# A change to a kernel

A Trainium2 kernel in raw Bass. Each change is traced through the code before it is run; then its result is given, and at the end why.

## The inputs

From the reference program:

~~~python
D_MODEL = 1024
BATCH = 1
SEQ = 256
DEPTH = 1
RNN_WIDTH = 512
RNN_BLOCKS = 8
RNN_BLOCK = RNN_WIDTH // RNN_BLOCKS
RNN_CONV = 4
RG_C = 8.0
NSA_HEADS = 8
NSA_KV_HEADS = 2
HEAD_DIM = 64
NSA_GROUP = NSA_HEADS // NSA_KV_HEADS
NSA_WIDTH = NSA_HEADS * HEAD_DIM
KV_WIDTH = NSA_KV_HEADS * HEAD_DIM
N_NSA_BRANCHES = 3
CMP_LEN = 32
CMP_STRIDE = 16
CMP_HIDDEN = 128
SEL_LEN = 64
SEL_TOPK = 16
WINDOW = 512
Q_BLOCK = 128
SC_WIDTH = 512
SC_CONV = 3
N_MIXERS = 3
N_GROUPS = 4
EXPERTS_PER_GROUP = 8
N_EXPERTS = N_GROUPS * EXPERTS_PER_GROUP
EXPERT_HIDDEN = 256
TOPK_IN_GROUP = 2
IN_SPLITS = (RNN_WIDTH, RNN_WIDTH, NSA_WIDTH) + (KV_WIDTH,) * 6 + (NSA_HEADS * N_NSA_BRANCHES,) + (SC_WIDTH,) * 3 + (N_MIXERS * D_MODEL,)
IN_WIDTH = sum(IN_SPLITS)
RMS_EPS = 1e-6
NEG_INF = -1e30
FORCE_SCORE = 1e6
kernel_name = 'hybrid_rglru_nsa_shortconv_hmoe'
~~~

The reference program's inputs, by name, type and shape:

~~~text
x: float32 [1, 256, 1024]
mix_norm: float32 [1, 1024]
w_in: float32 [1, 1024, 6936]
rnn_conv_w: float32 [1, 4, 512]
rnn_conv_b: float32 [1, 512]
rg_wa: float32 [1, 8, 64, 64]
rg_ba: float32 [1, 8, 64]
rg_wx: float32 [1, 8, 64, 64]
rg_bx: float32 [1, 8, 64]
rg_lambda: float32 [1, 512]
cmp_pe: float32 [1, 2, 32, 64]
cmp_w1: float32 [1, 2, 2048, 128]
cmp_b1: float32 [1, 2, 128]
cmp_w2: float32 [1, 2, 128, 64]
cmp_b2: float32 [1, 2, 64]
q_norm: float32 [1, 64]
k_norm: float32 [1, 3, 64]
sc_conv_w: float32 [1, 3, 512]
w_rnn_out: float32 [1, 512, 1024]
w_nsa_out: float32 [1, 512, 1024]
w_sc_out: float32 [1, 512, 1024]
w_out: float32 [1, 1024, 1024]
ffn_norm: float32 [1, 1024]
router_group_w: float32 [1, 1024, 4]
router_group_b: float32 [1, 4]
router_expert_w: float32 [1, 1024, 32]
router_expert_b: float32 [1, 32]
exp_w_gate: float32 [1, 32, 1024, 256]
exp_w_up: float32 [1, 32, 1024, 256]
exp_w_down: float32 [1, 32, 256, 1024]
~~~

## The kernel

This version passes the check below. Parts that the changes do not touch are left out, as marked.

~~~python
from contextlib import ExitStack
import numpy as np
import concourse.bass as bass
from concourse import mybir
fp32 = mybir.dt.float32
f32r = mybir.dt.float32r
i32 = mybir.dt.int32
ALU = mybir.AluOpType
ACT = mybir.ActivationFunctionType
AX = mybir.AxisListType
P = 128
S, D = 256, 1024
TT = S // P
KD = D // P
W4 = 512
CT = W4 // P
HD = 64
HEADS, GROUPS = 8, 2
HG = HEADS // GROUPS
NCMP, CL, CS = 15, 32, 16
LP = CL // 2
RNN_TAPS, SC_TAPS = 4, 3
NEG = -1e30
EPS = 1e-6
E, EG = 32, 4
NG = E // EG
F = 256
SLOTS = 32
MAXR = S // SLOTS
RING = 3
NLOAD = 6
NDOUBLE = 3
SLOT = 4096
CB = 512
C_RX, C_RY, C_Q, C_KC, C_KSL, C_KWN, C_SB, C_SC, C_SH, C_MG = (
    0, 512, 1024, 1536, 1792, 2048, 2328, 2840, 3352, 3864)
KVA = C_KWN - C_KC
KVB = C_SB - C_KWN
BR = (0, 2, 1)
LOADS = (["q", "kva", "kvb", "rx", "cmp", "ry", "sb", "sc", "sh"]
         + [f"{x}{b}" for b in BR for x in ("ga", "gb", "w")] + ["wo0", "wo1"])
LI = {n: i for i, n in enumerate(LOADS)}
UNITS = [(0, 0), (1, 0), (0, 1), (1, 1)]
def fills_of_unit(u):
    tt = UNITS[u][1]
    return [f"pt{u}_{br}{sb}" for br in range(2) for sb in range(tt + 1)] + [f"ptc{u}", f"o{u}"]
FILLS = ([f"xT{i}" for i in range(4)] + ["q0", "q1", "kva0", "kva1", "kvb0", "kvb1", "kc", "vc", "par", "rx0", "rx1",
# ... lines 48 to 54 left out
FI = {n: i for i, n in enumerate(FILLS)}
SPLIT = ["q", "kva", "kvb", "rx", "ry", "sb", "sc", "sh", "ga0", "gb0", "ga2", "gb2", "ga1", "gb1", "wo0", "wo1"]
SI = {n: 2 * i for i, n in enumerate(SPLIT)}
KH = KD // 2
MADE = {n: (f"{n}0", f"{n}1") for n in SPLIT[:8]}
MADE.update({n: (f"{n}_0", f"{n}_1") for n in SPLIT[8:14]})
MADE.update(wo0=("wo0", "wo1"), wo1=("wo2", "wo3"))
LAST_USE = {"cmp": "hid", **{f"w{b}": f"p{b}_3" for b in BR}}
# ... lines 63 to 67 left out
NROWS = _at
KR = 36
def trunk(nc, x, mix_norm, w_in, rnn_conv_w, rnn_conv_b, rg_wa, rg_ba, rg_wx, rg_bx, rg_lambda,
# ... lines 71 to 75 left out
    with ctx:
        def sb(name, shape, dt=fp32):
            return ctx.enter_context(nc.sbuf_tensor(name, shape, dt))
        def sem(name):
            return ctx.enter_context(nc.semaphore(name))
        ring = sb("ring", [P, RING, SLOT])
        split = ExitStack()
        with split:
            def sb_split(name, shape):
                return split.enter_context(nc.sbuf_tensor(name, shape, f32r))
# ... lines 86 to 105 left out
        b2 = sb("b2", [NCMP, 2, HD])
        rw = sb("rw", [P, KD, KR])
        rb = sb("rb", [P, KR])
        small = sb("small", [P, P])
# ... lines 110 to 114 left out
        def part(area, at, shape):
            n = int(np.prod(shape))
            v = area[:, at:at + n]
            names = "abcd"[:len(shape)]
            return v.rearrange(f"p ({' '.join(names)}) -> p {' '.join(names)}", **dict(zip(names, shape)))
        CTS = CT * S
# ... lines 121 to 158 left out
        x1 = part(a_sc, 0, (TT, D))
        x2T = gate[:].rearrange("p a n -> p (a n)").rearrange("p (k s) -> p k s", k=KD)
        xg = yT[:, 1].rearrange("p c s -> p (c s)").rearrange("p (k s) -> p k s", k=KD)
        o_sb = yT[:, 2].rearrange("p c s -> p (c s)")
        posx = part(a_att, 2 * SLOT, (TT, MAXR * E + EG))
        combx = part(a_att, 2 * SLOT + 640, (TT, MAXR * E + EG))
        hot = part(a_moe, 0, (TT, EG, SLOTS))
        hotw = part(a_moe, 256, (TT, EG, SLOTS))
        hotT = part(a_moe, 512, (TT, P))
        hs = part(a_moe, 768, (F,))
        h = part(a_moe, 1024, (F,))
        hT = part(a_moe, 1280, (2, P))
        lg = part(a_rnn, SLOT, (TT, KR))
        rt = part(a_rnn, SLOT + 80, (12, TT, E))
        rs = part(a_rnn, SLOT + 860, (12, TT))
        psum = ctx.enter_context(nc.psum_tensor("psum", [P, 8, 512], fp32))
        def bank(n):
            return psum[:, FI[n] % 4, :]
        def bank3(n, a, b):
            return bank(n)[:, 0:a * b].rearrange("p (a b) -> p a b", a=a)
        s_ps = [psum[:, b:b + 2, :].rearrange("p a (h s) -> p h a s", h=2) for b in (4, 6)]
        y_ps = psum[:, 0:4, :]
        xo = psum[:, 4:6, :]
        h_ps = psum[:, 6, :]
        t_ps = psum[:, 7, :]
        slot_full = [sem(f"slot_full{i}") for i in range(RING)]
        even_full = [sem(f"even_full{i}") for i in range(NLOAD)]
        odd_full = [sem(f"odd_full{i}") for i in range(NDOUBLE)]
        hi_ready, lo_ready, half_used, xh_ready = map(sem, ("hi_ready", "lo_ready", "half_used", "xh_ready"))
        bank_full = sem("bank_full")
        bank_free = [sem(f"bank_free{i}") for i in range(4)]
        x_loaded = [sem(f"x_loaded{t}") for t in range(TT)]
        gain_loaded, rows_loaded, small_loaded, x_again = map(sem, (
            "gain_loaded", "rows_loaded", "small_loaded", "x_again"))
        ident_ready, consts, pads = sem("ident_ready"), sem("consts"), sem("pads")
        dve_chain, act_chain, pool_chain = sem("dve_chain"), sem("act_chain"), sem("pool_chain")
        x_squares, x_mean, x_root, x_normed = map(sem, ("x_squares", "x_mean", "x_root", "x_normed"))
        qk_mean, qk_root, qk_normed = map(sem, ("qk_mean", "qk_root", "qk_normed"))
        lam_ready, lam_exp, lru_scale = map(sem, ("lam_ready", "lam_exp", "lru_scale"))
        u_ready, r_tanh, th_ready, negth_ready, root_ready = map(sem, (
            "u_ready", "r_tanh", "th_ready", "negth_ready", "root_ready"))
        cx_ready, kc_mean, kc_root, kc_normed = map(sem, ("cx_ready", "kc_mean", "kc_root", "kc_normed"))
        sc_shifted, sc_exped, pc_ready = map(sem, ("sc_shifted", "sc_exped", "pc_ready"))
        scores_full, scores_maxed, scores_exped, probs_ready = map(sem, (
            "scores_full", "scores_maxed", "scores_exped", "probs_ready"))
        y_rnn_ready, y_sc_ready, merged_ready = map(sem, ("y_rnn_ready", "y_sc_ready", "merged_ready"))
        x2_squares, x2_mean, x2_root, x2_normed = map(sem, (
            "x2_squares", "x2_mean", "x2_root", "x2_normed"))
        g_shifted, g_exped, m_shifted, m_exped, picks_ready, rounds_ready = map(sem, (
            "g_shifted", "g_exped", "m_shifted", "m_exped", "picks_ready", "rounds_ready"))
        kpair_done, down_done, gather_done, hotT_done, hT_done, scatter_done = map(sem, (
            "kpair_done", "down_done", "gather_done", "hotT_done", "hT_done", "scatter_done"))
        hot_ready, hotw_ready, silu_done, h_ready, hT_copied, hotT_copied = map(sem, (
            "hot_ready", "hotw_ready", "silu_done", "h_ready", "hT_copied", "hotT_copied"))
        xg_act, xg_dve, o_act, o_dve, y_ready, stored = map(sem, (
            "xg_act", "xg_dve", "o_act", "o_dve", "y_ready", "stored"))
        def copies(name):
            return 2 if name in ("cmp",) else 1
        def slot_count(name):
            i = LI[name]
            return 16 * sum(copies(LOADS[j]) for j in range(i % RING, i + 1, RING))
        def place(j, odd_group):
            return (odd[j][:, :], odd_full[j]) if odd_group and j < NDOUBLE else (even[j], even_full[j])
        def loaded(eng, name):
            eng.wait_ge(slot_full[LI[name] % RING], slot_count(name))
        def slot(name):
            return ring[:, LI[name] % RING, :]
        def full(eng, name):
            eng.wait_ge(bank_full, FI[name] + 1)
        def freed(ins, name):
            ins.then_inc(bank_free[FI[name] % 4], 1)
        def used(eng, name):
            if name in SI:
                eng.wait_ge(lo_ready, SI[name] + 2)
            else:
                full(eng, LAST_USE[name])
        def half_free(eng, n):
            if n >= 2:
                name, hf = SPLIT[(n - 2) // 2], n % 2
                if hf:
                    full(eng, MADE[name][1])
                else:
                    eng.wait_ge(half_used, (n - 2) // 2 + 1)
        def half_of(n):
            name, hf = SPLIT[n // 2], n % 2
            w = KH * {"kvb": KVB}.get(name, CB)
            return slot(name)[:, hf * w:(hf + 1) * w], w
        def bc(ap, shape):
            return ap.to_broadcast(shape)
        block = ctx.enter_context(nc.Block())
        wg_v = exp_w_gate[0].rearrange("(g e) (p k) f -> g p e (k f)", e=EG, p=P)
        wu_v = exp_w_up[0].rearrange("(g e) (p k) f -> g p e (k f)", e=EG, p=P)
        wd_v = exp_w_down[0].rearrange("(g e) (p c) n -> g p e c n", e=EG, p=P)
        win_v = w_in[0].rearrange("(k p) n -> p k n", p=P)
        @block.sync
        def _(sp):
            def columns(name, c0, n):
                dst = slot(name)[:, 0:KD * n].rearrange("p (k n) -> p k n", k=KD)
                sp.dma_start(dst, win_v[:, :, c0:c0 + n]).then_inc(slot_full[LI[name] % RING], 16)
            def whole(name, w):
                dst = slot(name)[:, :].rearrange("p (k n) -> p k n", k=CT)
                sp.dma_start(dst, w[0].rearrange("(k p) n -> p k n", p=P)).then_inc(slot_full[LI[name] % RING], 16)
            def experts(g, j, odd_group=False):
                dst, is_full = place(j, odd_group)
                if j < 4:
                    dst = dst.rearrange("p (m e n) -> p m e n", m=2, e=EG)
                    for m, w in enumerate((wg_v, wu_v)):
                        src = w[g][:, :, j * 2 * F:(j + 1) * 2 * F] if isinstance(g, int) else \
                            w[bass.ds(g, 1), :, :, j * 2 * F:(j + 1) * 2 * F].rearrange("g p e n -> p (g e) n")
                        sp.dma_start(dst[:, m], src).then_inc(is_full, 16)
                else:
                    dst = dst.rearrange("p (e c n) -> p e c n", e=EG, c=2)
                    for c in range(2):
                        lo = (j - 4) * CB
                        src = wd_v[g][:, :, c, lo:lo + CB] if isinstance(g, int) else \
                            wd_v[bass.ds(g, 1), :, :, c, lo:lo + CB].rearrange("g p e n -> p (g e) n")
                        sp.dma_start(dst[:, :, c, :], src).then_inc(is_full, 16)
            for t in range(TT):
                sp.dma_start(tok[:, t, :], x[0, t * P:(t + 1) * P, :]).then_inc(x_loaded[t], 16)
            for i, name in enumerate(LOADS):
                if name == "ga1":
                    full(sp, "p0_3")
                    experts(0, 2)
                elif name == "w1":
                    full(sp, "o3")
                    experts(0, 0)
# ... lines 285 to 287 left out
                if name == "q":
                    columns(name, C_Q, CB)
                elif name == "kva":
                    columns(name, C_KC, KVA)
                elif name == "kvb":
                    columns(name, C_KWN, KVB)
                elif name == "cmp":
                    for kv in range(2):
                        dst = slot(name)[:, kv * LP * P:(kv + 1) * LP * P].rearrange("p (l n) -> p l n", l=LP)
                        sp.dma_start(dst, cmp_w1[0, kv].rearrange("(l p) n -> p l n", p=P)
                                     ).then_inc(slot_full[i % RING], 16)
                elif name in ("rx", "ry", "sb", "sc", "sh"):
                    columns(name, dict(rx=C_RX, ry=C_RY, sb=C_SB, sc=C_SC, sh=C_SH)[name], CB)
                elif name[0] == "g":
                    columns(name, C_MG + int(name[2]) * D + (name[1] == "b") * CB, CB)
                elif name[0:2] == "wo":
                    dst = slot(name)[:, :].rearrange("p (k n) -> p k n", k=KD)
                    sp.dma_start(dst, w_out[0].rearrange("(k p) n -> p k n", p=P)[:, :, int(name[2]) * CB:][:, :, 0:CB]
                                 ).then_inc(slot_full[i % RING], 16)
                else:
                    whole(name, (w_rnn_out, w_nsa_out, w_sc_out)[int(name[1])])
            for j, name in ((3, "w1"), (4, "wo0"), (5, "wo1")):
# ... lines 310 to 312 left out
            for j in range(NDOUBLE):
                experts(1, j, True)
            def reload(g, it, odd_group, js):
                for j in js:
                    if j < NDOUBLE:
                        sp.wait_ge(kpair_done, it * 4 + (j - 7))
                    elif j < 4:
                        sp.wait_ge(kpair_done, it * 4 + (j - 3))
                    else:
                        sp.wait_ge(down_done, it * 2 + (j - 5))
                    experts(g, j, odd_group)
            reload(1, 1, True, range(NDOUBLE, NLOAD))
            with sp.Fori(1, NG // 2) as i:
                for b in range(2):
# ... lines 327 to 335 left out
            for i in range(4):
                sp.wait_ge(y_ready, i + 1)
                t, hf = i // 2, i % 2
                sp.dma_start(out[0, t * P:(t + 1) * P, hf * CB:(hf + 1) * CB], x1[:, t, hf * CB:(hf + 1) * CB]
                             ).then_inc(stored, 16)
            sp.wait_ge(stored, 64)
        @block.gpsimd
        def _(pool):
            g = nc.gpsimd
            n = [0]
            def step(ins):
                n[0] += 1
                ins.then_inc(pool_chain, 1)
            def settle():
                pool.wait_ge(pool_chain, n[0])
# ... lines 351 to 360 left out
            def rows(name, src, c0=0, c1=P):
                r = ROWS[name]
                g.dma_start(prow[r:r + src.shape[0], c0:c1], src).then_inc(rows_loaded, 16)
# ... lines 364 to 382 left out
            step(g.memset(ones[:], 1.0))
            step(g.iota(iot[:], pattern=[[1, SLOTS]], base=0, channel_multiplier=0, allow_small_or_imprecise_dtypes=True))
            step(g.iota(desc[:], pattern=[[-1, E]], base=E, channel_multiplier=0, allow_small_or_imprecise_dtypes=True))
            step(g.iota(thr[:], pattern=[[SLOTS, MAXR]], base=0, channel_multiplier=0, allow_small_or_imprecise_dtypes=True))
            settle()
            g.memset(rxp[:, :, 0:3], 0.0).then_inc(consts, 1)
            step(g.memset(wbd[:], 0.0))
            settle()
            for i, w in enumerate((rg_wa, rg_wx)):
                for hh in range(2):
                    g.dma_start(wbd[hh * HD:(hh + 1) * HD, i, :, hh * HD:(hh + 1) * HD],
                                w[0].rearrange("(c h) i j -> h i c j", h=2)[hh]).then_inc(small_loaded, 16)
            g.dma_start(w2[:], cmp_w2[0].rearrange("v p d -> p v d")).then_inc(small_loaded, 16)
            g.dma_start(b2[:], cmp_b2[0].partition_broadcast(NCMP)).then_inc(small_loaded, 16)
            g.dma_start(rw[:, :, 0:4], router_group_w[0].rearrange("(p k) e -> p k e", p=P)).then_inc(small_loaded, 16)
            g.dma_start(rw[:, :, 4:KR], router_expert_w[0].rearrange("(p k) e -> p k e", p=P)).then_inc(small_loaded, 16)
            g.dma_start(rb[:, 0:4], router_group_b[0].partition_broadcast(P)).then_inc(small_loaded, 16)
            g.dma_start(rb[:, 4:KR], router_expert_b[0].partition_broadcast(P)).then_inc(small_loaded, 16)
            g.memset(zp[:, :, 0:2], 0.0).then_inc(pads, 1)
            g.memset(vbd[:], 0.0).then_inc(pads, 1)
            g.memset(pc[:], 0.0).then_inc(pads, 1)
        N_ROWDMA, N_SMALLDMA = 12, 10
        @block.scalar
        def _(act):
            a = nc.scalar
            act.dma_start(gain[:], mix_norm[0].partition_broadcast(P)).then_inc(gain_loaded, 16)
            done = [0]
            def splits(upto):
                for n in range(done[0], upto):
                    if n % 2 == 0:
                        loaded(act, SPLIT[n // 2])
                    half_free(act, n)
                    src, w = half_of(n)
                    a.copy(wh[:, n % 2, 0:w], src).then_inc(hi_ready, 1)
                done[0] = max(done[0], upto)
            for t in range(TT):
                act.wait_ge(x_loaded[t], 16)
                a.activation(gate[:, 2 * t:2 * t + 2, :].rearrange("p k s -> p (k s)"), tok[:, t, :], ACT.Square,
                             accum_out=small[:, t:t + 1]).then_inc(x_squares, 1)
            act.wait_ge(x_mean, 1)
            a.activation(small[:, 4:6], small[:, 2:4], ACT.Sqrt).then_inc(x_root, 1)
            for i in range(4):
                full(act, f"xT{i}")
                a.copy(xh[:, 4 * (i // 2):4 * (i // 2) + 4, (i % 2) * P:(i % 2 + 1) * P],
                       bank3(f"xT{i}", 4, P)).then_inc(xh_ready, 1)
            splits(3)
            for t in range(TT):
                full(act, f"q{t}")
                freed(a.copy(q_sb[:, t, :], bank(f"q{t}")), f"q{t}")
            splits(5)
            for t in range(TT):
                name = f"kva{t}"
                full(act, name)
                for j in range(2):
                    a.copy(kdup[:, t, :, j, :], bank(name)[:, 0:256].rearrange("p (c d) -> p c d", d=HD))
                freed(a.copy(kvs[:, t, :], bank(name)[:, 256:512]), name)
            splits(7)
            for t in range(TT):
                name = f"kvb{t}"
# ... lines 442 to 444 left out
            splits(8)
            for i, name in enumerate(("kc", "vc")):
                full(act, name)
                freed(a.copy(kcv[:, i], bank3(name, 2, S)), name)
# ... lines 449 to 471 left out
            act.wait_ge(lru_scale, 1)
            for gname, dst, col in (("r", rg, 40), ("i", ig, 44)):
                for i in range(2):
                    name = f"{gname}{i}"
                    full(act, name)
                    for c in range(2):
                        ct = 2 * i + c
                        ins = a.activation(dst[:, ct, :], bank3(name, 2, S)[:, c, :], ACT.Tanh, scale=0.5,
                                           bias=small[:, col + ct:col + ct + 1])
                    freed(ins, name)
            act.wait_ge(bank_free[FI["r1"] % 4], FI["r1"] // 4 + 1)
            splits(13)
            for ct in range(CT):
                ins = a.activation(rg[:, ct, :], rg[:, ct, :], ACT.Tanh, scale=small[:, 48 + ct:49 + ct],
                                   bias=small[:, 48 + ct:49 + ct])
            ins.then_inc(th_ready, 1)
            def exps(n):
                tt = UNITS[n][1]
                w = P * (tt + 1)
                for br in range(2):
                    act.wait_ge(scores_maxed, 2 * n + br + 1)
                    for hh in range(HG):
                        ins = a.activation(s_sb[:, br, hh, 0:w], s_sb[:, br, hh, 0:w], ACT.Exp,
                                           bias=nm[:, br, hh:hh + 1], accum_out=l_sb[:, br, hh:hh + 1])
                    ins.then_inc(scores_exped, 1)
            def turned(n):
                tt = UNITS[n][1]
                for sbk in range(tt + 1):
                    name = f"pt{n}_0{sbk}"
                    full(act, name)
                    freed(a.copy(pT[:, 0, sbk], bank3(name, HG, P)), name)
                full(act, f"ptc{n}")
                freed(a.copy(pTc[:], bank(f"ptc{n}")[:, 0:P]), f"ptc{n}")
            def output(n):
                g, tt = UNITS[n]
                full(act, f"o{n}")
                freed(a.copy(yT[:, 1, 2 * g:2 * g + 2, tt * P:(tt + 1) * P], bank3(f"o{n}", 2, P)), f"o{n}")
            def gates(b, half):
                if b != BR[0]:
                    last = f"p{BR[BR.index(b) - 1]}_{2 * half + 1}"
                    act.wait_ge(bank_free[FI[last] % 4], FI[last] // 4 + 1)
                for t in range(TT):
                    name = f"g{'ab'[half]}{b}_{t}"
                    full(act, name)
                    freed(a.activation(gate[:, 2 * half + t, :], bank(name), ACT.Tanh, scale=0.5), name)
# ... lines 517 to 562 left out
            for i in range(4):
                full(act, f"mT{i}")
                a.mul(xh[:, 4 * (i // 2):4 * (i // 2) + 4, (i % 2) * P:(i % 2 + 1) * P],
                      bank3(f"mT{i}", 4, P), 0.5).then_inc(xh_ready, 1)
            splits(32)
            a.activation(small[:, 92:93], small[:, 4:5], ACT.Sqrt)
# ... lines 569 to 592 left out
                a.copy(hT[:], t_ps[:, 0:2 * P].rearrange("p (c s) -> p c s", c=2)).then_inc(hT_copied, 1)
                act.wait_ge(down_done, it * 2 + 1)
                a.copy(o_sb[:, 0:CB], xo[:, 0, :]).then_inc(o_act, 1)
        @block.vector
        def _(dve):
            v = nc.vector
            n = [0]
            last = [None]
            def do(ins):
                n[0] += 1
                ins.then_inc(dve_chain, 1)
                last[0] = (dve_chain, n[0])
            def signal(ins, s, value):
                ins.then_inc(s, 1)
                last[0] = (s, value)
            def free(ins, name):
                freed(ins, name)
                last[0] = (bank_free[FI[name] % 4], FI[name] // 4 + 1)
            def settle():
                dve.wait_ge(*last[0])
            def chain(ins):
                do(ins)
                settle()
            done = [0]
            def splits(upto):
                for m in range(done[0], upto):
                    dve.wait_ge(hi_ready, m + 1)
                    half_free(dve, m)
                    src, w = half_of(m)
                    signal(v.tensor_tensor(wl[:, m % 2, 0:w], src, wh[:, m % 2, 0:w].bitcast(fp32), ALU.subtract),
                           lo_ready, m + 1)
                done[0] = max(done[0], upto)
            def col(name, i=0, rows=slice(0, P)):
                return pcol[rows, ROWS[name] + i:ROWS[name] + i + 1]
            dve.wait_ge(x_squares, 2)
            signal(v.tensor_scalar(small[:, 2:4], small[:, 0:2], 1.0 / D, EPS, ALU.mult, ALU.add), x_mean, 1)
            settle()
            dve.wait_ge(x_root, 1)
            chain(v.reciprocal(small[:, 6:8], small[:, 4:6]))
            dve.wait_ge(gain_loaded, 16)
            for t in range(TT):
                signal(v.scalar_tensor_tensor(tok[:, t, :], tok[:, t, :], small[:, 6 + t:7 + t], gain[:],
                                              ALU.mult, ALU.mult), x_normed, t + 1)
            for i in range(4):
                dve.wait_ge(xh_ready, i + 1)
                c = slice(4 * (i // 2), 4 * (i // 2) + 4), slice((i % 2) * P, (i % 2 + 1) * P)
                free(v.tensor_tensor(xl[:, c[0], c[1]], bank3(f"xT{i}", 4, P), xh[:, c[0], c[1]].bitcast(fp32),
                                     ALU.subtract), f"xT{i}")
            splits(4)
            def wait_freed(eng, name):
                eng.wait_ge(bank_free[FI[name] % 4], FI[name] // 4 + 1)
            wait_freed(dve, "q1")
            heads = q_sb[:].rearrange("p t (h d) -> p (t h) d", d=HD)
            chain(v.tensor_tensor(sqs[:], q_sb[:], q_sb[:], ALU.mult))
            chain(v.tensor_reduce(ssq[:, :, 0:8], sqs[:].rearrange("p t (h d) -> p t h d", d=HD), AX.X, ALU.add))
            splits(6)
            for i, kk in enumerate((kvs, kvw)):
                wait_freed(dve, ("kva1", "kvb1")[i])
                if i:
                    splits(7)
                chain(v.tensor_tensor(sqs[:, :, 0:P], kk[:, :, 0:P], kk[:, :, 0:P], ALU.mult))
                chain(v.tensor_reduce(ssq[:, :, 8 + 2 * i:10 + 2 * i],
                                      sqs[:, :, 0:P].rearrange("p t (h d) -> p t h d", d=HD), AX.X, ALU.add))
# ... lines 656 to 669 left out
            for kv in range(2):
                for j in range(2):
                    r = slice(j * HD, (j + 1) * HD)
                    for hi in range(2):
                        src = kcv[r, kv].rearrange("p g (m l j) -> p j l g m", m=CS, j=2)[:, j, :, :, hi:hi + NCMP]
                        lo = hi * 8
                        pe = pcol[r, ROWS["pe"] + kv * LP + lo:ROWS["pe"] + kv * LP + lo + 8]
                        ins = v.tensor_tensor(
                            cx[r, kv, lo:lo + 8, :].rearrange("p l (g n) -> p l g n", g=GROUPS), src,
                            bc(pe.unsqueeze(2).unsqueeze(3), [HD, 8, GROUPS, NCMP]), ALU.add)
                        if kv == 1 and j == 1 and hi == 1:
                            signal(ins, cx_ready, 1)
                        else:
                            do(ins)
            splits(9)
# ... lines 685 to 687 left out
            do(v.tensor_tensor(hv, hv, bc(sq12[:, :, 0:HEADS].unsqueeze(3), [P, TT, HEADS, HD]), ALU.mult))
            for br, kk in enumerate((kvs, kvw)):
                for j in range(2):
                    c = HEADS + 2 * br
                    ins = v.tensor_tensor(kd[:, br, :, :, j * HD:(j + 1) * HD],
                                          kk[:, :, 0:P].rearrange("p t (g d) -> p t g d", d=HD),
                                          bc(sq12[:, :, c:c + 2].unsqueeze(3), [P, TT, GROUPS, HD]), ALU.mult)
                    if br == 1 and j == 1:
                        signal(ins, qk_normed, 1)
                    else:
                        do(ins)
            for t in range(TT):
                full(dve, f"qT{t}")
                free(v.tensor_scalar(qT[:, :, t * P:(t + 1) * P], bank3(f"qT{t}", CT, P), small[:, 60:61], None,
                                     ALU.mult), f"qT{t}")
            for i, name in enumerate(("kTs", "kTw")):
                full(dve, name)
                free(v.tensor_scalar(kT[:, i], bank3(name, GROUPS, S), col("kn", 1 + i), None, ALU.mult), name)
            splits(10)
            wait_freed(dve, "rx1")
            for k in range(RNN_TAPS):
                for ct in range(CT):
                    src = rxp[:, ct, k:k + S]
                    wk = col("cw", k * CT + ct)
                    if k == 0:
                        ins = v.tensor_scalar(u[:, ct, :], src, wk, col("cb", ct), ALU.mult, ALU.add)
                    else:
                        ins = v.scalar_tensor_tensor(u[:, ct, :], src, wk, u[:, ct, :], ALU.mult, ALU.add)
# ... lines 716 to 732 left out
            def maxima(n):
                tt = UNITS[n][1]
                w = P * (tt + 1)
                for br in range(2):
                    dve.wait_ge(scores_full, 2 * n + br + 1)
                    if n:
                        full(dve, f"ptc{n - 1}")
                    chain(v.tensor_tensor(s_sb[:, br].rearrange("p (h a) s -> p h a s", a=2)[:, :, :, 0:w],
                                          s_ps[br][:, :, :, 0:w],
                                          bc(cmask[:, 2 * P - w:2 * P].unsqueeze(1).unsqueeze(1), [P, 2, 2, w]), ALU.add))
                    signal(v.tensor_reduce(nm[:, br, :], s_sb[:, br, :, 0:w], AX.X, ALU.max, negate=True),
                           scores_maxed, 2 * n + br + 1)
            def probs(n):
                g, tt = UNITS[n]
                w = P * (tt + 1)
                for br in range(2):
                    dve.wait_ge(scores_exped, 2 * n + br + 1)
                    chain(v.reciprocal(l_sb[:, br, :], l_sb[:, br, :]))
                    gb = ngs[:, tt, :].rearrange("p (h b) -> p h b", b=3)[:, g * HG:(g + 1) * HG, br + 1]
                    chain(v.tensor_tensor(l_sb[:, br, :], l_sb[:, br, :], gb, ALU.mult))
                    signal(v.tensor_tensor(s_sb[:, br, :, 0:w], s_sb[:, br, :, 0:w],
                                           bc(l_sb[:, br, :].unsqueeze(2), [P, HG, w]), ALU.mult),
                           probs_ready, 2 * n + br + 1)
            def turned(n):
                tt = UNITS[n][1]
                for sbk in range(tt + 1):
                    name = f"pt{n}_1{sbk}"
                    full(dve, name)
                    free(v.tensor_copy(pT[:, 1, sbk], bank3(name, HG, P)), name)
# ... lines 762 to 900 left out
            for i in range(4):
                dve.wait_ge(xh_ready, 4 + i + 1)
                c = slice(4 * (i // 2), 4 * (i // 2) + 4), slice((i % 2) * P, (i % 2 + 1) * P)
                free(v.scalar_tensor_tensor(xl[:, c[0], c[1]], bank3(f"mT{i}", 4, P), 0.5,
# ... lines 905 to 931 left out
            def rtv(i, m=E):
                return rt[:, i, :, 0:m]
            def wide(ap, m):
                return bc(ap.unsqueeze(2), [P, TT, m])
            def first(values, top, m, key, dst):
                chain(v.tensor_tensor(rtv(key, m), values, wide(rs[:, top, :], m), ALU.is_equal))
                chain(v.tensor_tensor(rtv(key, m), rtv(key, m), bc(desc[:, 0:m].unsqueeze(1), [P, TT, m]), ALU.mult))
                chain(v.tensor_reduce(rs[:, 11, :], rtv(key, m), AX.X, ALU.max))
                chain(v.tensor_tensor(rtv(dst, m), rtv(key, m), wide(rs[:, 11, :], m), ALU.is_equal))
# ... lines 941 to 949 left out
            def by_group(ap):
                return ap.rearrange("p t (g e) -> p t g e", g=4)
            chain(v.tensor_tensor(by_group(rtv(5)), by_group(el), bc(rtv(3, 4).unsqueeze(3), [P, TT, 4, 8]), ALU.mult))
            chain(v.tensor_tensor(by_group(rtv(5)), by_group(rtv(5)), bc(rtv(4, 4).unsqueeze(3), [P, TT, 4, 8]), ALU.add))
            chain(v.tensor_reduce(rs[:, 5, :], rtv(5), AX.X, ALU.max))
            first(rtv(5), 5, E, 6, 7)
            chain(v.scalar_tensor_tensor(rtv(5), rtv(7), 2 * NEG, rtv(5), ALU.mult, ALU.add))
            chain(v.tensor_reduce(rs[:, 6, :], rtv(5), AX.X, ALU.max))
            signal(v.tensor_tensor(rs[:, 7, :], rs[:, 6, :], rs[:, 5, :], ALU.subtract), m_shifted, 1)
            first(rtv(5), 6, E, 6, 8)
            signal(v.tensor_tensor(rtv(9), rtv(7), rtv(8), ALU.add), picks_ready, 1)
            dve.wait_ge(m_exped, 1)
# ... lines 962 to 985 left out
            def one_hot(c, value):
                signal(v.tensor_tensor(hot[:], bc(iot[:].unsqueeze(1).unsqueeze(1), [P, TT, EG, SLOTS]),
                                       bc(posx[:, :, c].unsqueeze(3), [P, TT, EG, SLOTS]), ALU.is_equal),
                       hot_ready, value)
            def one_hot_weighted(c, value):
                settle()
                signal(v.tensor_tensor(hotw[:], hot[:], bc(combx[:, :, c].unsqueeze(3), [P, TT, EG, SLOTS]), ALU.mult),
                       hotw_ready, value)
            one_hot(slice(0, EG), 1)
            one_hot_weighted(slice(0, EG), 1)
            chain(v.tensor_reduce(small[0:1, 112:113], small[0:1, 104:112], AX.X, ALU.add))
            signal(v.tensor_copy(nrounds[:], small[0:1, 112:113]), rounds_ready, 1)
# ... lines 998 to 1013 left out
            for i in range(4):
                t, hf = i // 2, i % 2
                if i == 0:
                    dve.wait_ge(scatter_done, nr * (2 * NG))
                c = slice(hf * CB, (hf + 1) * CB)
                v.tensor_tensor(x1[:, t, c], y_ps[:, i, :], x1[:, t, c], ALU.add).then_inc(y_ready, 1)
        @block.tensor
        def _(pe):
            t_ = nc.tensor
            def open_(name):
                n = FI[name]
                if n >= 4:
                    pe.wait_ge(bank_free[n % 4], n // 4)
            def close(ins, name):
                ins.then_inc(bank_full, 1)
            def wait_freed(name):
                pe.wait_ge(bank_free[FI[name] % 4], FI[name] // 4 + 1)
            def view(name, k, n):
                return slot(name)[:, 0:k * n].rearrange("p (k n) -> p k n", k=k)
            def by_tokens(name, w, t, c0, n, lhs, k_n=KD):
                dst = bank(name)[:, 0:n]
                for k in range(k_n):
                    ins = t_.matmul(dst, lhs[:, k, t * P:(t + 1) * P], w[:, k, c0:c0 + n], start=k == 0, stop=k == k_n - 1)
                return ins
            def split_block(load, channels=False, turned=None):
                names = MADE[load]
                n = {"kvb": KVB}.get(load, CB)
                for hf in range(2):
                    m = SI[load] + hf
                    if turned:
                        wait_freed(f"{turned}{2 * hf}")
                        wait_freed(f"{turned}{2 * hf + 1}")
                    pe.wait_ge(hi_ready, m + 1)
                    pe.wait_ge(lo_ready, m + 1)
                    whv, wlv = (t[:, m % 2, 0:KH * n].rearrange("p (k n) -> p k n", k=KH) for t in (wh, wl))
                    for i, name in enumerate(names):
                        if hf == 0:
                            open_(name)
                        for c in range(2 if channels else 1):
                            for k in range(KH):
                                kk = hf * KH + k
                                first, final = kk == 0 and c == 0, kk == KD - 1
                                if channels:
                                    dst = bank(name)[:, c * S:(c + 1) * S]
                                    cols = slice((2 * i + c) * P, (2 * i + c + 1) * P)
                                    pairs = ((whv[:, k, cols], xh[:, kk, :]), (whv[:, k, cols], xl[:, kk, :]),
                                             (wlv[:, k, cols], xh[:, kk, :]))
                                else:
                                    dst = bank(name)[:, 0:n]
                                    cols = slice(i * P, (i + 1) * P)
                                    pairs = ((xh[:, kk, cols], whv[:, k, :]), (xh[:, kk, cols], wlv[:, k, :]),
                                             (xl[:, kk, cols], whv[:, k, :]))
                                for q, (lhs, rhs) in enumerate(pairs):
                                    ins = t_.matmul(dst, lhs, rhs, start=first and q == 0, stop=final and q == 2,
                                                    skip_group_check=channels)
                        if hf == 1:
                            close(ins, name)
                    if hf == 0:
                        ins.then_inc(half_used, 1)
            pe.wait_ge(ident_ready, 1)
            def turn_tokens(names, ready=None, by_half=True):
                for i, name in names:
                    t, k0 = (i % 2, 4 * (i // 2)) if by_half else (i // 2, 4 * (i % 2))
                    if ready is not None:
                        ready(i)
                    open_(name)
                    for k in range(4):
                        ins = t_.transpose(bank(name)[:, k * P:(k + 1) * P], tok[:, t, (k0 + k) * P:(k0 + k + 1) * P],
                                           ident[:, :])
                    close(ins, name)
            turn_tokens([(i, f"xT{i}") for i in range(4)], lambda i: pe.wait_ge(x_normed, i % 2 + 1))
            split_block("q", turned="xT")
            split_block("kva")
            split_block("kvb")
            wait_freed("kva1")
            for i, name in enumerate(("kc", "vc")):
                open_(name)
                for g in range(GROUPS):
                    for t in range(TT):
                        ins = t_.transpose(bank(name)[:, g * S + t * P:g * S + (t + 1) * P],
                                           kdup[:, t, i * GROUPS + g].rearrange("p j d -> p (j d)"), ident[:, :])
                close(ins, name)
            pe.wait_ge(consts, 1)
            pe.wait_ge(rows_loaded, 16 * N_ROWDMA)
            open_("par")
            close(t_.transpose(bank("par")[:, 0:P], prow[:, :], ident[:, :]), "par")
            split_block("rx", channels=True)
            pe.wait_ge(qk_normed, 1)
            for t in range(TT):
                open_(f"qT{t}")
                for c in range(CT):
                    ins = t_.transpose(bank(f"qT{t}")[:, c * P:(c + 1) * P], q_sb[:, t, c * P:(c + 1) * P], ident[:, :])
                close(ins, f"qT{t}")
            for br, name in enumerate(("kTs", "kTw")):
                open_(name)
                for g in range(GROUPS):
                    for t in range(TT):
                        ins = t_.transpose(bank(name)[:, g * S + t * P:g * S + (t + 1) * P], kd[:, br, t, g, :],
                                           ident[:, :])
                close(ins, name)
            loaded(pe, "cmp")
            pe.wait_ge(cx_ready, 1)
            open_("hid")
            w1 = slot("cmp")[:, :].rearrange("p (v l n) -> p v l n", v=2, l=LP)
            for kv in range(2):
                for lp in range(LP):
                    ins = t_.matmul(bank("hid")[:, kv * 32:kv * 32 + 30], w1[:, kv, lp, :], cx[:, kv, lp, :],
                                    start=lp == 0, stop=lp == LP - 1)
            close(ins, "hid")
            def scores(n):
                g, tt = UNITS[n]
                w = P * (tt + 1)
                for br in range(2):
                    if n:
                        pe.wait_ge(scores_maxed, 2 * n + br - 1)
                    for hh in range(HG):
                        hd = g * HG + hh
                        r = slice((hd % 2) * HD, (hd % 2 + 1) * HD)
                        ins = t_.matmul(s_ps[br][:, hh // 2, hh % 2, 0:w], qT[r, hd // 2, tt * P:(tt + 1) * P], kT[r, br, g, 0:w],
                                        start=True, stop=True)
                    ins.then_inc(scores_full, 1)
            split_block("ry", channels=True)
            wait_freed("kTw")
            wait_freed("hid")
            scores(0)
            pe.wait_ge(small_loaded, 16 * N_SMALLDMA)
            open_("cmp2")
            for kv in range(2):
                for g in range(GROUPS):
                    c0 = (kv * GROUPS + g) * HD
                    ins = t_.matmul(bank("cmp2")[0:NCMP, c0:c0 + HD], hid[:, kv, g * NCMP:(g + 1) * NCMP], w2[:, kv, :],
                                    start=True, stop=True)
            close(ins, "cmp2")
            pe.wait_ge(u_ready, 1)
            for i, gname in enumerate("ri"):
                for hf in range(2):
                    name = f"{gname}{hf}"
                    open_(name)
                    for c in range(2):
                        ct = 2 * hf + c
                        ins = t_.matmul(bank(name)[:, c * S:(c + 1) * S], wbd[:, i, ct, :], u[:, ct, :],
                                        start=True, stop=True)
                    close(ins, name)
            split_block("sb", channels=True)
            pe.wait_ge(kc_normed, 1)
            open_("kcT")
            for g in range(GROUPS):
                ins = t_.transpose(bank("kcT")[:, g * 16:g * 16 + NCMP], kcd[0:NCMP, g, :], ident[0:NCMP, 0:NCMP])
            close(ins, "kcT")
            split_block("sc", channels=True)
            wait_freed("kcT")
            for a in range(2):
# ... lines 1166 to 1207 left out
            def gates(b, half):
                split_block(f"g{'ab'[half]}{b}")
            def product(b):
                loaded(pe, f"w{b}")
                for i in range(4):
                    half, t = i // 2, i % 2
                    name = f"p{b}_{i}"
                    open_(name)
                    close(by_tokens(name, view(f"w{b}", CT, D), t, half * CB, CB, k_n=CT, lhs=yT[:, b]), name)
# ... lines 1217 to 1246 left out
            def zero(name):
                wait_freed(name)
                t_.matmul(y_ps[:, FI[name] % 4, :], nmask[0:1, 1, 0:1].to_broadcast([1, P]),
                          cmask[0:1, 0:1].to_broadcast([1, CB]), start=True, stop=True)
# ... lines 1251 to 1255 left out
            A = rt[:, 9]
# ... lines 1257 to 1261 left out
            def gather(value):
                pe.wait_ge(hot_ready, value)
                hv = hot[:].rearrange("p t e s -> p t (e s)")
                for b in range(2):
                    for k in range(4):
                        for t in range(TT):
                            ins = t_.matmul(xo[:, b, k * P:(k + 1) * P], tok[:, t, (4 * b + k) * P:(4 * b + k + 1) * P],
                                            hv[:, t, :], start=t == 0, stop=t == TT - 1)
                    ins.then_inc(gather_done, 1)
# ... lines 1271 to 1274 left out
            with pe.Fori(0, nr * (NG // 2)) as i:
                for odd_group in (False, True):
# ... lines 1277 to 1279 left out
                    for j in range(4):
                        w, is_full = place(j, odd_group)
                        pe.wait_ge(is_full, (i if j < NDOUBLE else it) * 32 + 32)
                        w = w.rearrange("p (m e k f) -> p e k m f", m=2, e=EG, k=2)
                        for k in range(2):
# ... lines 1285 to 1302 left out
                    for hf in range(2):
                        pe.wait_ge(even_full[4 + hf], it * 32 + 32)
                        pe.wait_ge((xg_act, xg_dve)[hf], it + 2)
                        w = even[4 + hf].rearrange("p (e c n) -> p e c n", e=EG, c=2)
                        for c in range(2):
# ... lines 1308 to 1312 left out
                    for hf in range(2):
                        pe.wait_ge((o_act, o_dve)[hf], it + 1)
                        for t in range(TT):
                            ins = t_.matmul(y_ps[:, 2 * t + hf, :], hotT[:, t, :], o_sb[:, hf * CB:(hf + 1) * CB],
                                            start=False, stop=False, skip_group_check=True)
                        ins.then_inc(scatter_done, 1)
NAMES = ['x', 'mix_norm', 'w_in', 'rnn_conv_w', 'rnn_conv_b', 'rg_wa', 'rg_ba', 'rg_wx', 'rg_bx', 'rg_lambda',
# ... lines 1320 to 1323 left out
def kernel(**inputs):
# ... lines 1325 to 1328 left out
    for name in NAMES:
        a = np.ascontiguousarray(inputs[name])
        arrays[f"in_{name}"] = a
        args.append(nc.dram_tensor(f"in_{name}", a.shape, mybir.dt.from_np(a.dtype), kind="ExternalInput").ap())
    args.append(nc.dram_tensor("out_0", (1, S, D), fp32, kind="ExternalOutput").ap())
# ... lines 1334 to 1337 left out
~~~

## The check

Each version is built for the chip and then run in the instruction-level simulator with its race detector on. The run must end, and the outputs must be finite and agree with the reference within bounds. A version can fail by a data race, a semaphore race, a deadlock, NaN or inf, wrong values, a read of memory that it has not written, or a refusal by the build. The simulator fills memory that was never written with NaN and refuses most reads of bytes that still belong to an earlier tile.

## Change 1, to the kernel above

~~~diff
--- before.py
+++ after.py
@@ -184,7 +184,8 @@
         slot_full = [sem(f"slot_full{i}") for i in range(RING)]
         even_full = [sem(f"even_full{i}") for i in range(NLOAD)]
         odd_full = [sem(f"odd_full{i}") for i in range(NDOUBLE)]
-        hi_ready, lo_ready, half_used, xh_ready = map(sem, ("hi_ready", "lo_ready", "half_used", "xh_ready"))
+        hi_ready, lo_ready, hi_used, lo_used, xh_ready = map(sem, (
+            "hi_ready", "lo_ready", "hi_used", "lo_used", "xh_ready"))
         bank_full = sem("bank_full")
         bank_free = [sem(f"bank_free{i}") for i in range(4)]
         x_loaded = [sem(f"x_loaded{t}") for t in range(TT)]
@@ -232,13 +233,17 @@
                 eng.wait_ge(lo_ready, SI[name] + 2)
             else:
                 full(eng, LAST_USE[name])
-        def half_free(eng, n):
+        def high_free(eng, n):
+            if n >= 2:
+                eng.wait_ge(hi_used, n - 1)
+                eng.wait_ge(lo_ready, n - 1)
+        def low_free(eng, n):
             if n >= 2:
                 name, hf = SPLIT[(n - 2) // 2], n % 2
                 if hf:
                     full(eng, MADE[name][1])
                 else:
-                    eng.wait_ge(half_used, (n - 2) // 2 + 1)
+                    eng.wait_ge(lo_used, (n - 2) // 2 + 1)
         def half_of(n):
             name, hf = SPLIT[n // 2], n % 2
             w = KH * {"kvb": KVB}.get(name, CB)
@@ -411,7 +416,7 @@
                 for n in range(done[0], upto):
                     if n % 2 == 0:
                         loaded(act, SPLIT[n // 2])
-                    half_free(act, n)
+                    high_free(act, n)
                     src, w = half_of(n)
                     a.copy(wh[:, n % 2, 0:w], src).then_inc(hi_ready, 1)
                 done[0] = max(done[0], upto)
@@ -617,7 +622,7 @@
             def splits(upto):
                 for m in range(done[0], upto):
                     dve.wait_ge(hi_ready, m + 1)
-                    half_free(dve, m)
+                    low_free(dve, m)
                     src, w = half_of(m)
                     signal(v.tensor_tensor(wl[:, m % 2, 0:w], src, wh[:, m % 2, 0:w].bitcast(fp32), ALU.subtract),
                            lo_ready, m + 1)
@@ -1043,33 +1048,32 @@
                     if turned:
                         wait_freed(f"{turned}{2 * hf}")
                         wait_freed(f"{turned}{2 * hf + 1}")
-                    pe.wait_ge(hi_ready, m + 1)
-                    pe.wait_ge(lo_ready, m + 1)
-                    whv, wlv = (t[:, m % 2, 0:KH * n].rearrange("p (k n) -> p k n", k=KH) for t in (wh, wl))
-                    for i, name in enumerate(names):
-                        if hf == 0:
-                            open_(name)
-                        for c in range(2 if channels else 1):
-                            for k in range(KH):
-                                kk = hf * KH + k
-                                first, final = kk == 0 and c == 0, kk == KD - 1
-                                if channels:
-                                    dst = bank(name)[:, c * S:(c + 1) * S]
-                                    cols = slice((2 * i + c) * P, (2 * i + c + 1) * P)
-                                    pairs = ((whv[:, k, cols], xh[:, kk, :]), (whv[:, k, cols], xl[:, kk, :]),
-                                             (wlv[:, k, cols], xh[:, kk, :]))
-                                else:
-                                    dst = bank(name)[:, 0:n]
-                                    cols = slice(i * P, (i + 1) * P)
-                                    pairs = ((xh[:, kk, cols], whv[:, k, :]), (xh[:, kk, cols], wlv[:, k, :]),
-                                             (xl[:, kk, cols], whv[:, k, :]))
-                                for q, (lhs, rhs) in enumerate(pairs):
-                                    ins = t_.matmul(dst, lhs, rhs, start=first and q == 0, stop=final and q == 2,
-                                                    skip_group_check=channels)
-                        if hf == 1:
-                            close(ins, name)
-                    if hf == 0:
-                        ins.then_inc(half_used, 1)
+                    for low in range(2):
+                        pe.wait_ge((hi_ready, lo_ready)[low], m + 1)
+                        wv = (wh, wl)[low][:, m % 2, 0:KH * n].rearrange("p (k n) -> p k n", k=KH)
+                        for i, name in enumerate(names):
+                            if hf == 0 and not low:
+                                open_(name)
+                            for c in range(2 if channels else 1):
+                                for k in range(KH):
+                                    kk = hf * KH + k
+                                    for xp in ((xh,) if low else (xh, xl)):
+                                        start = kk == 0 and c == 0 and xp is xh and not low
+                                        stop = kk == KD - 1 and low == 1
+                                        if channels:
+                                            ct = 2 * i + c
+                                            ins = t_.matmul(bank(name)[:, c * S:(c + 1) * S],
+                                                            wv[:, k, ct * P:(ct + 1) * P], xp[:, kk, :],
+                                                            start=start, stop=stop, skip_group_check=True)
+                                        else:
+                                            ins = t_.matmul(bank(name)[:, 0:n], xp[:, kk, i * P:(i + 1) * P],
+                                                            wv[:, k, :], start=start, stop=stop)
+                            if hf == 1 and low:
+                                close(ins, name)
+                        if not low:
+                            ins.then_inc(hi_used, 1)
+                        elif hf == 0:
+                            ins.then_inc(lo_used, 1)
             pe.wait_ge(ident_ready, 1)
             def turn_tokens(names, ready=None, by_half=True):
                 for i, name in names:
~~~

### Trace

1. Hunks in order.
 - Semaphores: `half_used` goes; `hi_used` and `lo_used` come.
 - `half_free` becomes `high_free` (waits on `hi_used` and `lo_ready`) and `low_free` (the old body with `lo_used`).
 - ACT `splits`: the write of `wh[:, n % 2]` is now guarded by `high_free`.
 - DVE `splits`: the write of `wl[:, m % 2]` is now guarded by `low_free`.
 - PE `split_block`: per half, a high pass (`wh` with `xh`, `xl`) and then a low pass (`wl` with `xh`). The `lo_ready` wait moves between them, and start, stop, close and increments are rewritten.

2. Semaphore count. One name replaces two removed uses, a net gain of one. The printed list comes to roughly ninety, and the Trainium skill's overview gives 256 per core. No printed line still names `half_used` or `half_free`. Parts of the kernel are left out, so a use there cannot be seen.

3. ACT overwriting `wh`. Is slot n % 2 still being read?
 - Its previous content is half n-2, with two readers: DVE (`src` minus `wh`, incrementing `lo_ready` to m+1 = n-1) and the PE high pass.
 - PE increments `hi_used` once per half, on the last high matmul, so half n-2 makes it n-1.
 - n=2: waits for `hi_used` >= 1 and `lo_ready` >= 1, meaning half 0 is read by both. n=3: 2 and 2. n=12 (sc, half 0): 11 and 11, half 10 being sb half 0. n=31: 30 and 30, half 29.
 - The low pass takes `(wh, wl)[low]` with low=1, which is `wl`, so PE does not touch `wh` again for that half.
 - The increment is on an engine instruction, and the Trainium skill's TensorE page says matmuls start and end in program order, so the last one covers the earlier ones of both banks. `wh` is covered from both readers.

4. DVE overwriting `wl`. Half m-2 is read only by the low pass.
 - Even m: `lo_used` >= (m-2)//2+1. PE adds one per load, in the low pass of hf 0. m=2 needs 1 (q half 0); m=4 needs 2 (kva half 0); m=30 needs 15 (wo0 half 0). These match.
 - Odd m: `full(eng, MADE[name][1])`. The close for `names[1]` is on the last low matmul of hf 1, after every read of `wl` slot 1. m=3 waits for q1; m=31 waits for wo1.
 - DVE reads `wh[m % 2]` after `hi_ready` >= m+1. Could ACT already have put half m+2 there? That write needs `lo_ready` >= m+1, which is this very subtract. Closed.

5. PE reads of `wh`, `wl`, `xh` and `xl`.
 - The high pass waits for `hi_ready` m+1, the low pass for `lo_ready` m+1, and `wl` is used only in the second.
 - `xl` is read in the high pass. For q the `turned` waits stay ahead of the `low` loop: hf 0 waits for xT0 and xT1 (kk 0 to 3, both token tiles), hf 1 for xT2 and xT3. Those frees come from the DVE writes of `xl`, which follow `xh_ready`. So the first read at q, half 0, finds both written.

6. Accumulation flags, plain case (q, half 0).
 - The first matmul on bank q0 is kk=0, `xp is xh`, low=0: start. kk=0 with `xl` does not start. The low pass has `not low` false, so it never restarts.
 - Per bank: 8 high products and 4 low for hf 0, the same for hf 1, 24 in all, as 3 x 8 before.
 - Stop is at kk=7 with low=1, where only `xh` runs, so one stop per bank, on the closing matmul.
 - The two names lie in different banks, so one start does not clear the other's bits. Both groups were already open together across halves before.

7. Accumulation flags, channel case (rx).
 - Start only at c=0, kk=0, `xh`, high. That clears the whole 2 KiB bank's bits, by the Trainium skill's PSUM page. Columns 256 to 511 (c=1) then have clear bits, and their first matmul overwrites. All c=1 products come after that start.
 - The low pass comes after both, so it adds. Column slice `ct * P` with ct = 2i+c is the old slice, and `skip_group_check=True` equals the old `channels`.
 - The three products are the same; only fp32 summation order changes, a rounding matter.

8. Operand shapes. `wv` is the old `whv` or `wlv` view, [P, 4, n], n = 512 or 280 for kvb. `xp[:, kk, i * P:(i + 1) * P]` is the old slice. Dtypes and buffers do not change.

9. One increment per instruction? hf 0 high: `hi_used`. hf 0 low: `lo_used`. hf 1 high: `hi_used`. hf 1 low: `close` per bank only. No instruction gets two.

10. Deadlock. ACT now also waits for `lo_ready`; can DVE be waiting on ACT?
 - The old even wait (`half_used`) followed PE's `lo_ready` and `hi_ready` waits for half n-2, so it implied both new conditions. The old odd wait (`full` of the second name) did as well. ACT's new wait is therefore weaker at each n.
 - DVE's conditions are the old ones with `lo_used` placed at the same completion point.
 - PE waits for the same set per half: `hi_ready`, both `open_` banks, `lo_ready`. Formerly `lo_ready` preceded the opens. Does moving the opens ahead matter? They wait on frees of earlier banks, which must arrive before hf 0 finishes in either order.
 - First trips: ACT does n=0 and 1, PE takes half 0 high after xT0 and xT1, DVE `splits(4)` gives lo 0, ACT n=2 proceeds. No cycle is added.

11. What order did ACT lose? Formerly passing half n meant PE's low pass of half n-2 was over; now only its high pass is.
 - The low pass reads `wl` and `xh` and writes its banks. ACT never writes `wl`. Its evacuations wait by `full(act, ...)` on each bank, and closes occur in the same order.
 - ACT rewrites `xh` only at mT, after `full(act, f"mT{i}")`, and those transposes follow the earlier blocks on PE. So nothing printed leaned on the lost order. The merge and attend parts are partly left out.

12. Ring reload. `used` waits for `lo_ready` >= SI+2; for q that is 2, after both subtracts, each of which waited for ACT's copy. PE does not read the ring for split loads. ACT's `loaded` wait on a slot semaphore is passed before its copy, hence before the next DMA into that slot increments it.

13. Semaphore races. `hi_used` and `lo_used` are raised by PE alone, `lo_ready` by DVE alone, each in order, with no clears in these lines.

14. Weighing. No fault was found. The riskiest new access is ACT's earlier write to `wh[:, n % 2]`, closed by the two waits `hi_used` >= n-1 and `lo_ready` >= n-1, one per reader. The residual risk is in unprinted lines. The forecast is a pass.

Verdict before the run: it passes the check (chance of passing: 92 in 100).

### Result

The version passed the check.

## Why change 1 passed

A near version failed with a data race:

~~~text
RaceCondition: Single-core race (core 0)
WRITE(wh) without proper synchronization with prior op READ(wh) which is DVE instruction #9, but this WRITE is only synchronized with DVE instructions through #6.
Prior Instruction I-775 : DVE TensorTensor wait:S[hi_ready]>=1 out=[dt.float32r@wl_set:[[4096, 128], [1, 2048]]] in=[dt.float32@ring_set:[[12288, 128], [1, 2048]], dt.float32@wh_set:[[4096, 128], [1, 2048]]] op=AluOpType.subtract  update:S[lo_ready]++1
Current Instruction I-443 : ACT TensorCopy wait:S[hi_used]>=1 out=[dt.float32r@wh_set:[[4096, 128], [1, 2048]]] in=[dt.float32@ring_set+4096:[[12288, 128], [1, 2048]]]  update:S[hi_ready]++1
~~~

From that version to this one:

~~~diff
--- before.py
+++ after.py
@@ -237,4 +237,5 @@
             if n >= 2:
                 eng.wait_ge(hi_used, n - 1)
+                eng.wait_ge(lo_ready, n - 1)
         def low_free(eng, n):
             if n >= 2:
~~~

The tightest place is ACT overwriting `wh[:, n % 2]`. That buffer half has two readers: PE's high pass, and DVE's subtract `wh[:, m % 2, 0:w].bitcast(fp32)`, which makes `wl`. Before the change, PE waited for `lo_ready` before any matmul of a half, so `half_used` (or the `full` wait on the second name) also told ACT that DVE had read `wh`. After it, the high pass no longer waits for `lo_ready`, so `hi_used` does not cover DVE's subtract of that half. `eng.wait_ge(lo_ready, n - 1)` in `high_free` restores the order against DVE.

The near version lacks exactly that line. Its message pairs DVE I-775, the subtract reading `wh` at its first half and raising `lo_ready`, waiting `hi_ready]>=1` (m=0), with ACT I-443, a copy into `wh` at the same offset, reading the ring at +4096 and waiting only `hi_used]>=1` (n=2, kva's first half). ACT was synchronized with DVE only through #6, while the read is #9. With the line, n=2 also waits for `lo_ready` >= 1, which that subtract raises. The rule, from the message and code: a write needs an ordering from every earlier reader, and a semaphore of one reader does not speak for a reader on another engine unless the signalling engine had itself waited for that one first.

The trace in hindsight. The forecast was right. Step 3 decided it: it named both readers of `wh` and gave each its wait, with n=2 needing 1 and 1, n=12 needing 11 and 11, n=31 needing 30 and 30; these recount correctly. Step 10 is right that the old waits implied both new ones, and step 14 picked the pair that the near version raced on.

Step 2 is loose: "a net gain of one" is right (one name out, two in), but "One name replaces" is false: two names, `hi_used` and `lo_used`, replace one, `half_used`, whose declaration and two uses, one in `half_free` and one in `split_block`, the diff removes.

Steps 2 and 11 rest partly on left-out lines, as they say. The pass settles those doubts for the simulator; a chip was not run.

To carry over. When a wait is moved later or split between two passes, list every reader of each reused buffer and check that the writer still waits for each one, since the old single semaphore may have carried a second reader's completion through the wait that moved.
